# A change to a kernel

A Trainium2 kernel in raw Bass. Each change is traced through the code before it is run; then its result is given, and at the end why.

## The inputs

From the reference program:

~~~python
D_MODEL = 1024
BATCH = 1
SEQ = 512
DEPTH = 1
GRID_W = 64
CTX_LEN = 256
D_HYENA = 512
HYENA_ORDER = 2
FILTER_EMB = 33
FILTER_WIDTH = 64
FILTER_TARGET = 1e-2
FAST_DECAY_PCT = 0.3
SLOW_DECAY_PCT = 1.5
N_HEADS = 4
HEAD_DIM = 64
D_ATTN = N_HEADS * 2 * HEAD_DIM
ROPE_BASE = 10000.0
Q_BLOCK = 128
D_FF = ((8 * D_MODEL + 3 * 256 - 1) // (3 * 256)) * 256
EPS = 1e-6
OFF_Q = (HYENA_ORDER + 1) * D_HYENA
OFF_K = OFF_Q + D_ATTN
OFF_V = OFF_K + D_ATTN
OFF_G = OFF_V + D_ATTN
N_COLS = OFF_G + 2 * D_MODEL
DEPTH_2 = 2
N_MIXERS = 2
CHUNK = 128
GMLP_WIDTH = 2 * D_MODEL
GMLP_GROUPS = 8
GMLP_GROUP_DIM = GMLP_WIDTH // GMLP_GROUPS
FOX_HEAD_DIM = 64
FOX_HEADS = D_MODEL // FOX_HEAD_DIM
FOX_WIDTH = FOX_HEADS * FOX_HEAD_DIM
D_FF_2 = 4 * D_MODEL
N_GMLP = (DEPTH_2 + 1) // 2
N_FOX = DEPTH_2 // 2
RMS_EPS = 1e-6
LN_EPS = 1e-5
_drawn_inputs = setup_inputs
def setup_inputs(seed=0):
    out = dict(first_inputs(seed))
    for name, value in second_inputs(seed + 1).items():
        if name != "x":
            out[name + "_2"] = value
    return out
def setup_inputs(seed=0):
    import zlib
    import numpy as np
    out = dict(_drawn_inputs(seed))
    spreads = {}
    factors = {'g_mix_post': 2.955,
     'g_ffn_post': 3.081,
     'hy_conv_b': 8.0,
     'hy_f_b1': 3.416,
     'hy_f_b2': 2.826,
     'hy_f_freq': 8.0,
     'lambda_q1': 8.0,
     'lambda_k1': 8.0,
     'lambda_q2': 3.493,
     'att_subln_g': 4.174,
     'gmlp_ln_g_2': 7.426,
     'gmlp_ln_b_2': 7.322,
     'fox_q_g_2': 8.0,
     'fox_k_g_2': 8.0,
     'mix_norm_g_2': 3.221}
    for name, (base, spread) in spreads.items():
        noise = np.random.default_rng([zlib.crc32(name.encode()), seed]).standard_normal(out[name].shape)
        drawn = base * np.exp(spread * noise) if base else spread * noise
        out[name] = __import__('jax').numpy.asarray(drawn.astype(out[name].dtype))
    for name, factor in factors.items():
        out[name] = (out[name] * factor).astype(out[name].dtype)
    return out
~~~

## The kernel

This version passes the check below. Parts that the changes do not touch are left out, as marked.

~~~python
import math
from contextlib import ExitStack
import concourse.bass as bass
from concourse import mybir
F32 = mybir.dt.float32
F32R = mybir.dt.float32r
ALU = mybir.AluOpType
ACT = mybir.ActivationFunctionType
AX = mybir.AxisListType
P = 128
D = 1024
KD = D // P
L = 512
NT = L // P
CTX = 256
NKEY = L + CTX
KT = NKEY // P
HEADS = 4
HY = 512
HC = HY // P
FF = 2816
FC = FF // P
EPS = 1e-6
LN_EPS = 1e-5
LAM_INIT = 0.2
MAGIC = 12582912.0
RING = 4
ADA_T = 48
PHASES = [("hyena", 12, 12), ("qkv", 12, 12), ("mix", 24, 32), ("wout", 8, 8), ("gateup", 44, 44),
# ... lines 30 to 33 left out
TB, CB = {}, {}
_t, _c = 0, RING
for _n, _nt, _nc in PHASES:
    TB[_n], CB[_n] = _t, _c
    _t += _nt
    _c += _nc
TILES = _t
COLS, NCOLS = {}, 0
# ... lines 42 to 47 left out
NORMS = ["mix_pre", "ctx", "mix_post", "ffn_pre", "ffn_post", "g_mix", "mlp0", "fox", "mlp1"]
def build(nc, a):
    ctx = ExitStack()
    with ctx:
        def sb(name, shape, dt=F32):
            return ctx.enter_context(nc.sbuf_tensor(name, shape, dt))
        def sem(name):
            return ctx.enter_context(nc.semaphore(name))
        def overlay(start, specs):
            with ExitStack() as s:
                if start:
                    s.enter_context(nc.sbuf_tensor(f"gap_{specs[0][0]}", [P, start // 4], F32))
                return [s.enter_context(nc.sbuf_tensor(n, sh, dt)) for n, sh, dt in specs]
        KB = 1024
# ... lines 62 to 71 left out
        blk64 = sb("blk64", [P, P])
        ident = sb("ident", [P, P])
        rot = sb("rot", [P, P])
        cmask = sb("cmask", [P, P])
        acol = sb("acol", [P, 64])
        small = sb("small", [P, 96])
        zcol = sb("zcol", [P, 1])
        epsc = sb("epsc", [P, 2])
        sq = [sb(f"sq{i}", [P, L]) for i in range(2)]
        tmp = [sb(f"tmp{i}", [P, L]) for i in range(2)]
        std = sb("std", [P, L])
        rstd = sb("rstd", [P, L])
        HB = 0
        BIG = 32 * KB
        hh, hl = overlay(HB, [("h_hi", [P, KD, L], F32R), ("h_lo", [P, KD, L], F32R)])
# ... lines 87 to 120 left out
        (foh, fol, wf, lf, cpos, cneg, fsq, frs, qa, ka, fvT, fvn, fsg, fp, fpT) = overlay(BIG, [
            ("fo_hi", [P, KD, L], F32R), ("fo_lo", [P, KD, L], F32R), ("wf", [P, KD, 16], F32),
            ("lf", [16, 4, L], F32), ("cpos", [16, L], F32), ("cneg", [16, L], F32),
            ("fsq", [P, 2, L], F32), ("frs", [P, L], F32),
            ("qa", [66, 2, L], F32), ("ka", [66, 2, L], F32), ("fvT", [P, L], F32), ("fvn", [P, NT, P], F32),
            ("fsg", [P, L], F32), ("fp", [P, 2, L], F32), ("fpT", [P, NT, L], F32)])
        with ExitStack() as s:
            bank = [s.enter_context(nc.psum_tensor(f"bank{i}", [P, L], F32)) for i in range(8)]
        acc, aux = bank[0:4], bank[4:8]
        with ExitStack() as s:
            sc0, sc1, trT = (s.enter_context(nc.psum_tensor(n, [P, 2 * L], F32)) for n in ("scores0", "scores1", "weightsT"))
        scores = [sc0, sc1]
        w_landed = [sem(f"w_landed{i}") for i in range(RING)]
        w_hi, w_lo, w_used, ada_used, c_free = (sem(n) for n in ("w_hi", "w_lo", "w_used", "ada_used", "c_free"))
        d_cols, d_filt, d_dft, d_att, d_x, d_ws, d_wf, d_c, d_crow, d_out, d_filt2 = (sem(n) for n in (
            "d_cols", "d_filt", "d_dft", "d_att", "d_x", "d_ws", "d_wf", "d_c", "d_crow", "d_out", "d_filt2"))
# ... lines 137 to 147 left out
        x_rd = sem("x_rd")
# ... lines 149 to 162 left out
        x_sq, x_ss, x_std, x_rs, x_qk, x_vt, x_vtr, x_vn, x_sg, x_s, x_mk, x_mx, x_p, x_rc, x_pn, x_pt, x_pe, x_o, x_og, x_hi, x_lo = (
            sem(n) for n in ("x_sq", "x_ss", "x_std", "x_rs", "x_qk", "x_vt", "x_vtr", "x_vn", "x_sg", "x_s", "x_mk",
                             "x_mx", "x_p", "x_rc", "x_pn", "x_pt", "x_pe", "x_o", "x_og", "x_hi", "x_lo"))
        def col(name, k=0, n=1, rows=P):
            return cols[0:rows, COLS[name] + k:COLS[name] + k + n]
        ACOL = {"mix_pre": 0, "ctx": 8, "mix_post": 16, "ffn_pre": 24, "ffn_post": 32}
        def adac(part, k, which=0):
            m = (part * KD + k) * 2 + which
            return ada[:, m:m + 1]
# ... lines 172 to 184 left out
        PRE = [n for n in NORMS if n not in ("mix_post", "ffn_post")]
        POST = ["mix_post", "ffn_post"]
        TAIL = "dn1b"
        block = ctx.enter_context(nc.Block())
        @block.sync
        def _(sp):
            sp.dma_start(cols[:], a["cols"]).then_inc(d_cols, 16)
            sp.dma_start(zT[:], a["zT"]).then_inc(d_filt, 16)
            sp.dma_start(fw1[:], a["fw1"]).then_inc(d_filt, 16)
            sp.dma_start(fw2[:], a["fw2"]).then_inc(d_filt, 16)
            sp.dma_start(fw3[:], a["fw3"]).then_inc(d_filt2, 16)
            sp.dma_start(dec[:], a["decay"]).then_inc(d_filt2, 16)
            sp.dma_start(hb[:], a["hbias"]).then_inc(d_filt2, 16)
            sp.dma_start(C0[:], a["dft"][0]).then_inc(d_filt2, 16)
            sp.dma_start(S0[:], a["dft"][1]).then_inc(d_filt2, 16)
            for s in range(RING):
                sp.dma_start(raw[s][:], a["w"][s:s + 1].rearrange("o p k n -> p (o k) n")).then_inc(w_landed[s], 16)
            with sp.Fori(1, ADA_T // RING) as i:
                for s in range(RING):
                    sp.wait_ge(ada_used, i * RING + (s - RING + 1))
                    sp.dma_start(raw[s][:], a["w"][bass.ds(i * RING + s, 1)].rearrange("o p k n -> p (o k) n")).then_inc(w_landed[s], 16)
            for s in range(RING):
                sp.wait_ge(ada_used, ADA_T - RING + s + 1)
                sp.dma_start(raw[s][:], a["w"][ADA_T + s:ADA_T + s + 1].rearrange("o p k n -> p (o k) n")).then_inc(w_landed[s], 16)
            with sp.Fori(1, TILES // RING) as i:
                for s in range(RING):
                    sp.wait_ge(w_lo, i * RING + (s - RING + 1))
                    sp.dma_start(raw[s][:], a["w"][bass.ds(i * RING + (s + ADA_T), 1)].rearrange("o p k n -> p (o k) n")).then_inc(w_landed[s], 16)
        @block.gpsimd
        def _(g):
# ... lines 215 to 236 left out
        def _(act):
            A = nc.scalar.activation
# ... lines 239 to 242 left out
            def one(ap):
                return ap.rearrange("p (o n) -> p o n", o=1)
            def hi_split(v, s, first=False):
                act.wait_ge(w_landed[s], v * 4 + (16 * (ADA_T // RING) + 16 - 4 * s))
                if not first:
                    act.wait_ge(w_used, v - (RING - 1))
                A(whi[s][:], raw[s][:], ACT.Copy).then_inc(w_hi, 1)
            def norm_act(name):
                n = NORMS.index(name)
                act.wait_ge(nm_sum, n * KD + KD)
                W = norm_of(name)[5]
                A(std[:, 0:W], aux[3][:, 0:W], ACT.Sqrt, bias=epsc[:, 0:1]).then_inc(nm_std, 1)
            def norm_apply_act(name):
                n = PRE.index(name)
                _, _, sh, hi_, _, W = norm_of(name)
                for k in range(KD):
                    act.wait_ge(nm_tmp, n * KD + k + 1)
                    A(hi_[:, k, :], tmp[k % 2][:, 0:W], ACT.Identity, bias=sh(k)).then_inc(h_hi, 1)
# ... lines 261 to 303 left out
            def v_natural(h):
                act.wait_ge(v_tr, h + 1)
                A(vN[:, h, 0:4, :], aux[2][:].rearrange("p (t n) -> p t n", t=4), ACT.Copy)
                A(vN[:, h, 4:6, :], aux[3][:, 0:CTX].rearrange("p (t n) -> p t n", t=2), ACT.Copy).then_inc(v_nat, 1)
# ... lines 308 to 411 left out
            def mlp_up(i, base, nbase):
                for s in range(RING):
                    v = i * RING + (base + s)
                    hi_split(v + 2, (s + 2) % RING)
                    act.wait_ge(w_used, v + 1)
                    A(sq[s % 2][:], acc[s][:], ACT.Relu).then_inc(c_free, 1)
                    act.wait_ge(m_rsq, i * RING + (nbase + s + 1))
                    A(mh[:, bass.ds(i * 4 + s, 1), :], tmp[s % 2][:].rearrange("p (o n) -> p o n", o=1), ACT.Copy).then_inc(m_rhi, 1)
            def mlp(layer, last):
                for half in range(2):
                    n = layer * 2 + half
                    with act.Fori(0, 4) as i:
                        mlp_up(i, TB[f"up{layer}{'ab'[half]}"], n * 16)
                    b = TB[f"dn{layer}{'ab'[half]}"]
                    for v in range(b, b + 16):
                        if v + 2 < TILES:
                            hi_split(v + 2, (v + 2) % RING)
# ... lines 429 to 432 left out
            norm_apply_act("fox")
            act.dma_start(wf[:], a["wf"]).then_inc(d_wf, 16)
            act.wait_ge(x_fl, 1)
            A(lf[:, 0, :], aux[0][0:16, :], ACT.Identity, bias=col("b_f", rows=16)).then_inc(x_lf, 1)
            act.wait_ge(x_lf, 1)
            A(lf[:, 1, :], lf[:, 0, :], ACT.Abs).then_inc(x_lf, 1)
            act.wait_ge(x_lf, 2)
            A(lf[:, 2, :], lf[:, 1, :], ACT.Exp, scale=-1.0).then_inc(x_lf, 1)
            act.wait_ge(x_lf, 3)
            A(lf[:, 1, :], lf[:, 2, :], ACT.Ln, bias=ones[0:16, 0:1]).then_inc(x_lf, 1)
            act.wait_ge(x_c, 2)
            act.dma_start(a["scratch"][0], cpos[:]).then_inc(d_c, 16)
            act.dma_start(a["scratch"][1], cneg[:]).then_inc(d_c, 16)
            act.wait_ge(d_c, 32)
            act.wait_ge(x_ini, 2)
            with act.Fori(0, 8) as i:
                for e in range(2):
                    act.dma_start(qa[65:66, e, :], a["scratch"][0, bass.ds(i * 2 + e, 1), :]).then_inc(d_crow, 16)
                    act.dma_start(ka[64:65, e, :], a["scratch"][1, bass.ds(i * 2 + e, 1), :]).then_inc(d_crow, 16)
                for s in range(RING):
                    v = i * RING + (TB["fox"] + s)
                    hi_split(v + 2, (s + 2) % RING)
                    act.wait_ge(w_used, v + 1)
                    if s < 2:
                        A(fsq[:, s, :], acc[s][:], ACT.Square).then_inc(x_sq, 1)
                        act.wait_ge(x_ss, i * 2 + (s + 1))
                        act.wait_ge(x_rs, i * 2 + s) if s else None
                        A(std[:], aux[3][:], ACT.Sqrt, bias=epsc[:, 0:1]).then_inc(x_std, 1)
                    elif s == 2:
                        A(fvT[:], acc[2][:], ACT.Copy).then_inc(x_vt, 1)
                        act.wait_ge(x_vtr, i + 1)
                        A(fvn[:], aux[3][:].rearrange("p (t n) -> p t n", t=NT), ACT.Copy).then_inc(x_vn, 1)
                    else:
                        A(fsg[:], acc[3][:], ACT.Sigmoid).then_inc(x_sg, 1)
                for e in range(2):
                    for qi in range(NT):
                        n = e * 4 + qi
                        W = (qi + 1) * P
                        act.wait_ge(x_mx, i * 8 + (n + 1))
                        A(fp[:, qi % 2, 0:W], aux[qi % 2][:, 0:W], ACT.Exp, bias=small[:, 40 + n:41 + n],
                          accum_out=small[:, 48 + n:49 + n]).then_inc(x_p, 1)
                        act.wait_ge(x_pt, i * 8 + (n + 1))
                        if qi == 0 and e == 1:
                            act.wait_ge(x_o, i * 2 + 1)
                        A(fpT[:, 0:qi + 1, qi * P:(qi + 1) * P], aux[2][:, 0:W].rearrange("p (t n) -> p t n", n=P), ACT.Copy).then_inc(x_pe, 1)
                act.wait_ge(x_og, i + 2)
                A(foh[:, bass.ds(i, 1), :], tmp[0][:].rearrange("p (o n) -> p o n", o=1), ACT.Copy).then_inc(x_hi, 1)
# ... lines 480 to 484 left out
            for k in range(KD):
                act.wait_ge(c_free, CB["dn1b"] + k + 1)
                act.dma_start(a["out"][:, k, :], xT[:, k, :]).then_inc(d_out, 16)
            act.wait_ge(d_out, 16 * KD)
        @block.tensor
        def _(pe):
            mm = nc.tensor.matmul
            def tile(v, s, bank_, xh, xl, blocks=8, start=True, stop=True, last=True, first_block=0, free=None):
                pe.wait_ge(w_lo, v + 1)
                if free is not None:
                    pe.wait_ge(c_free, free)
                for k in range(blocks):
                    b = first_block + k
                    m1 = mm(bank_, whi[s][:, b, :], xh[k], start=start and k == 0, stop=False)
                    mm(bank_, whi[s][:, b, :], xl[k], start=False, stop=False)
                    m1 = mm(bank_, wlo[s][:, b, :], xh[k], start=False, stop=stop and k == blocks - 1)
                if last:
                    m1.then_inc(w_used, 1)
            def chunks(t, n0, n1):
                return [t[:, k, :] for k in range(n0, n1)]
            def norm_pe(name):
                n = NORMS.index(name)
                W = norm_of(name)[5]
                for k in range(KD):
                    pe.wait_ge(nm_sq, n * KD + k + 1)
                    mm(aux[3][:, 0:W], ones_d[:], sq[k % 2][:, 0:W], start=k == 0, stop=k == KD - 1).then_inc(nm_sum, 1)
            H = (chunks(hh, 0, KD), chunks(hl, 0, KD))
            pe.wait_ge(d_filt, 48)
# ... lines 513 to 585 left out
            def rotate(u):
                pe.wait_ge(c_free, CB["qkv"] + u + 1)
                if u:
                    pe.wait_ge(q_done, u)
                mm(aux[2][:], rot[:], qe[:, u % 2, 0:L], start=True, stop=True).then_inc(q_rot, 1)
            def v_transposes(h):
                pe.wait_ge(c_free, CB["qkv"] + h + 9)
                pe.wait_ge(kv_ev, h + 5)
                if h == 0:
                    pe.wait_ge(q_done, 8)
                else:
                    pe.wait_ge(v_nat, h)
                for t in range(KT):
                    b = aux[2] if t < 4 else aux[3]
                    m1 = nc.tensor.transpose(b[:, (t % 4) * P:(t % 4 + 1) * P], qe[:, h % 2, t * P:(t + 1) * P], ident[:])
                m1.then_inc(v_tr, 1)
# ... lines 602 to 623 left out
                def score(qi):
                    for m in range(2):
                        n = (h * NT + qi) * 2 + m
                        if n >= 2:
                            pe.wait_ge(a_p, n - 1)
                        r = slice(64 * m, 64 * m + 64)
                        mm(scores[m][:, 0:L], qT[r, h, qi * P:(qi + 1) * P], kT[r, h, 0:L], start=True, stop=True)
                        mm(scores[m][:, L:NKEY], qT[r, h, qi * P:(qi + 1) * P], kT[r, h, L:NKEY], start=True, stop=True).then_inc(a_s, 1)
                def weights_t(qi):
                    n = h * NT + qi
                    pe.wait_ge(a_cm, n + 1)
                    if n:
                        pe.wait_ge(a_ev, n)
                    for t in range(KT):
                        m1 = nc.tensor.transpose(trT[:, t * P:(t + 1) * P], pp[:, qi % 2, 0, t * P:(t + 1) * P], ident[:])
                    m1.then_inc(a_tr, 1)
# ... lines 640 to 688 left out
            def g_in(first):
                with pe.Fori(0, 4) as i:
                    for s in range(4):
                        tile(i * 4 + (TB["g_in"] + first + s), s, acc[s][:], *H, free=i * 4 + (CB["g_in"] + first + s - 3))
# ... lines 693 to 704 left out
            def spatial(c):
                pe.wait_ge(gvn, c + 1)
                if c >= 4:
                    pe.wait_ge(gta, c - 3)
                for t in range(NT):
                    m1 = mm(acc[c % 4][:, t * P:(t + 1) * P], vn[:, c % 2, t * P:(t + 1) * P], wsT[:, c // 2, :], start=True, stop=True)
                m1.then_inc(gsp, 1)
# ... lines 712 to 723 left out
            def wide(name, xh, xl):
                with pe.Fori(0, 2) as i:
                    for cc in range(4):
                        for part in range(2):
                            tile(i * 8 + (TB[name] + 2 * cc + part), (2 * cc + part) % 4, acc[cc][:], chunks(xh, 8 * part, 8 * part + 8),
                                 chunks(xl, 8 * part, 8 * part + 8), start=part == 0, stop=part == 1,
                                 free=i * 4 + (CB[name] + cc - 3) if part == 0 else None)
            wide("g_out", ghi, glo)
            def mlp(layer):
                for half in range(2):
                    up, dn = f"up{layer}{'ab'[half]}", f"dn{layer}{'ab'[half]}"
                    pe.wait_ge(c_free, CB[up])
                    with pe.Fori(0, 4) as i:
                        for s in range(4):
                            tile(i * 4 + (TB[up] + s), s, acc[s][:], *H, free=i * 4 + (CB[up] + s - 3))
                    pe.wait_ge(c_free, CB[dn])
                    pe.wait_ge(m_rlo, 16 * (layer * 2 + half + 1))
                    wide(dn, mh, ml)
            norm_pe("mlp0")
# ... lines 743 to 745 left out
            pe.wait_ge(h_lo, 6 * KD)
            pe.wait_ge(d_wf, 16)
            for part in (hh, hl):
                for k in range(KD):
                    m1 = mm(aux[0][0:16, :], wf[:, k, :], part[:, k, :].bitcast(F32), start=part is hh and k == 0, stop=part is hl and k == KD - 1)
            m1.then_inc(x_fl, 1)
            pe.wait_ge(c_free, CB["fox"])
            pe.wait_ge(x_lf, 1)
            with pe.Fori(0, 8) as i:
                def project(s):
                    tile(i * 4 + (TB["fox"] + s), s, acc[s][:], *H, free=i * 4 + (CB["fox"] + s - 3))
                project(0)
                for s in range(2):
                    project(s + 1)
                    pe.wait_ge(x_sq, i * 2 + (s + 1))
                    if s == 0:
                        pe.wait_ge(x_og, i + 1)
                    else:
                        pe.wait_ge(x_std, i * 2 + 1)
                    mm(aux[3][:], blk64[:], fsq[:, s, :], start=True, stop=True).then_inc(x_ss, 1)
                project(3)
                pe.wait_ge(x_vt, i + 1)
                pe.wait_ge(x_std, i * 2 + 2)
                for t in range(NT):
                    m1 = nc.tensor.transpose(aux[3][:, t * P:(t + 1) * P], fvT[:, t * P:(t + 1) * P], ident[:])
                m1.then_inc(x_vtr, 1)
                pe.wait_ge(x_qk, i * 2 + 2)
                pe.wait_ge(d_crow, i * 64 + 64)
                def score(n):
                    e, qi = n // 4, n % 4
                    pe.wait_ge(x_p, i * 8 + (n + 7 if False else n - 1)) if n >= 2 else None
                    mm(aux[qi % 2][:, 0:(qi + 1) * P], qa[:, e, qi * P:(qi + 1) * P], ka[:, e, 0:(qi + 1) * P],
                       start=True, stop=True).then_inc(x_s, 1)
                def weights_t(n):
                    e, qi = n // 4, n % 4
                    pe.wait_ge(x_pn, i * 8 + (n + 1))
                    if n:
                        pe.wait_ge(x_pe, i * 8 + n)
                    for t in range(qi + 1):
                        m1 = nc.tensor.transpose(aux[2][:, t * P:(t + 1) * P], fp[:, qi % 2, t * P:(t + 1) * P], ident[:])
                    m1.then_inc(x_pt, 1)
                def out(e):
                    pe.wait_ge(x_pe, i * 8 + (4 * e + 4))
                    if e == 0:
                        pe.wait_ge(x_vn, i + 1)
                    r = slice(64 * e, 64 * e + 64)
                    for t in range(NT):
                        m1 = mm(aux[3][r, t * P:L], fvn[:, t, r], fpT[:, t, t * P:L], start=t == 0, stop=t == NT - 1)
                    m1.then_inc(x_o, 1)
                for n in range(8):
                    score(n)
                    if n:
                        weights_t(n - 1)
                    if n == 4:
                        out(0)
                weights_t(7)
                out(1)
            pe.wait_ge(c_free, CB["fox_out"])
            pe.wait_ge(x_lo, KD)
            with pe.Fori(0, 2) as i:
                for s in range(4):
# ... lines 807 to 811 left out
        def _(v):
            V = nc.vector
            TT = V.tensor_tensor
            STT = V.scalar_tensor_tensor
            step = [0]
            def then(ins):
                step[0] += 1
                ins.then_inc(v_step, 1)
                v.wait_ge(v_step, step[0])
            def one(ap):
                return ap.rearrange("p (o n) -> p o n", o=1)
            def norm_dve(name):
                n = NORMS.index(name)
                src, W = norm_of(name)[0], norm_of(name)[5]
                for k in range(KD):
                    if k >= 2:
                        v.wait_ge(nm_sum, n * KD + k - 1)
                    TT(sq[k % 2][:, 0:W], src[:, k, 0:W], src[:, k, 0:W], ALU.mult).then_inc(nm_sq, 1)
                v.wait_ge(nm_std, n + 1)
                then(V.reciprocal(rstd[:, 0:W], std[:, 0:W]))
            def norm_apply(name):
                n = PRE.index(name)
                src, g, sh, hi_, lo_, W = norm_of(name)
                def lo_of(k):
                    v.wait_ge(h_hi, n * KD + k + 1)
                    STT(out=lo_[:, k, :], in0=tmp[k % 2][:, 0:W], scalar=sh(k), in1=hi_[:, k, :].bitcast(F32), op0=ALU.add,
                        op1=ALU.subtract).then_inc(h_lo, 1)
                for k in range(KD):
                    if k >= 2:
                        lo_of(k - 2)
                        v.wait_ge(h_lo, n * KD + k - 1)
                    STT(out=tmp[k % 2][:, 0:W], in0=src[:, k, :], scalar=g(k), in1=rstd[:, 0:W], op0=ALU.mult, op1=ALU.mult).then_inc(nm_tmp, 1)
                lo_of(KD - 2)
                lo_of(KD - 1)
                v.wait_ge(h_lo, n * KD + KD)
            def residual(name):
                src, g = norm_of(name)[0:2]
                for k in range(KD):
                    then(STT(out=tmp[k % 2][:], in0=src[:, k, :], scalar=g(k), in1=rstd[:], op0=ALU.mult, op1=ALU.mult))
                    m1 = TT(xT[:, k, :], xT[:, k, :], tmp[k % 2][:], ALU.add)
                    if k == KD - 1:
                        then(m1)
# ... lines 854 to 911 left out
            def z_lo(c):
                v.wait_ge(hy_zhi, c + 1)
                TT(zlo[:, c, :], tmp[c % 2][:], zhi[:, c, :].bitcast(F32), ALU.subtract).then_inc(hy_zlo, 1)
# ... lines 915 to 983 left out
            def evacuate(name, dst, n_tiles, add=False):
                with v.Fori(0, 2) as i:
                    for s in range(4):
                        v.wait_ge(w_used, i * (4 * n_tiles) + (TB[name] + n_tiles * (s + 1)))
                        d = dst[:, bass.ds(i * 4 + s, 1), :]
                        if add:
                            TT(d, one(acc[s][:]), d, ALU.add).then_inc(c_free, 1)
                        else:
                            V.tensor_copy(d, one(acc[s][:])).then_inc(c_free, 1)
                v.wait_ge(c_free, CB[name] + 8)
# ... lines 994 to 1019 left out
            def g_lo(c):
                v.wait_ge(ghis, c + 1)
                TT(glo[:, c, :], gt[:, c % 2, 1, :], ghi[:, c, :].bitcast(F32), ALU.subtract).then_inc(glos, 1)
            for c in range(16):
# ... lines 1024 to 1026 left out
                TT(gt[:, c % 2, 0, :].rearrange("p (t n) -> p t n", n=P), acc[c % 4][:].rearrange("p (t n) -> p t n", n=P),
                   bsb[:, c // 2:c // 2 + 1, :].to_broadcast([P, NT, P]), ALU.add).then_inc(gta, 1)
                v.wait_ge(gta, c + 1)
                TT(gt[:, c % 2, 1, :], gt[:, c % 2, 0, :], guT[:, c, :], ALU.mult).then_inc(gtm, 1)
# ... lines 1031 to 1035 left out
            def mlp(layer):
                for half in range(2):
                    n = 16 * (layer * 2 + half)
                    with v.Fori(0, 4) as i:
                        for s in range(4):
                            v.wait_ge(c_free, i * 4 + (CB[f"up{layer}{'ab'[half]}"] + s + 1))
                            TT(tmp[s % 2][:], sq[s % 2][:], sq[s % 2][:], ALU.mult).then_inc(m_rsq, 1)
                            v.wait_ge(m_rhi, i * 4 + (n + s + 1))
                            TT(ml[:, bass.ds(i * 4 + s, 1), :], one(tmp[s % 2][:]), mh[:, bass.ds(i * 4 + s, 1), :].bitcast(F32),
                               ALU.subtract).then_inc(m_rlo, 1)
                    evacuate(f"dn{layer}{'ab'[half]}", xT, 2, add=True)
            mlp(0)
            V.memset(qa[64:66, :, :], 1.0).then_inc(x_ini, 1)
            V.memset(ka[64:66, :, :], 1.0).then_inc(x_ini, 1)
            norm_dve("fox")
            norm_apply("fox")
            v.wait_ge(x_lf, 4)
            then(V.memset(lf[:, 2, :], 1.0))
            then(STT(out=lf[:, 3, :], in0=lf[:, 0, :], scalar=0.0, in1=lf[:, 1, :], op0=ALU.min, op1=ALU.subtract))
            V.tensor_tensor_scan(cpos[:], lf[:, 2, :], lf[:, 3, :], 0.0, ALU.mult, ALU.add).then_inc(x_c, 1)
            v.wait_ge(x_c, 1)
            V.tensor_scalar(cneg[:], cpos[:], -1.0, None, ALU.mult).then_inc(x_c, 1)
            v.wait_ge(x_c, 2)
            V.memset(tmp[1][:, 0:1], 0.0).then_inc(x_og, 1)
            with v.Fori(0, 8) as i:
                for s in range(2):
                    v.wait_ge(x_std, i * 2 + (s + 1))
                    if s:
                        v.wait_ge(x_qk, i * 2 + 1)
                    V.reciprocal(frs[:], std[:]).then_inc(x_rs, 1)
                    v.wait_ge(x_rs, i * 2 + (s + 1))
                    if s:
                        v.wait_ge(x_sg, i + 1)
                    dst = (qa, ka)[s]
                    for e in range(2):
                        r = slice(64 * e, 64 * e + 64)
                        g_ = small[r, 7:8] if s == 0 else cols[r, COLS["k_g"]:COLS["k_g"] + 1]
                        m1 = STT(out=dst[0:64, e, :], in0=acc[s][r, :], scalar=g_, in1=frs[r, :], op0=ALU.mult, op1=ALU.mult)
                    m1.then_inc(x_qk, 1)
                v.wait_ge(x_qk, i * 2 + 2)
                V.memset(tmp[1][:, 0:1], 0.0).then_inc(c_free, 4)
                for n in range(8):
                    e, qi = n // 4, n % 4
                    W = (qi + 1) * P
                    b = aux[qi % 2]
                    v.wait_ge(x_s, i * 8 + (n + 1))
                    TT(b[:, qi * P:W], b[:, qi * P:W], cmask[:], ALU.add).then_inc(x_mk, 1)
                    v.wait_ge(x_mk, i * 8 + (n + 1))
                    V.reduce_max(small[:, 56 + n:57 + n], b[:, 0:W], AX.X).then_inc(x_rc, 1)
                    v.wait_ge(x_rc, i * 8 + (n + 1))
                    V.tensor_scalar(small[:, 40 + n:41 + n], small[:, 56 + n:57 + n], -1.0, None, ALU.mult).then_inc(x_mx, 1)
                    v.wait_ge(x_p, i * 8 + (n + 1))
                    V.reciprocal(small[:, 64 + n:65 + n], small[:, 48 + n:49 + n]).then_inc(x_rd, 1)
                    v.wait_ge(x_rd, i * 8 + (n + 1))
                    V.tensor_scalar(fp[:, qi % 2, 0:W], fp[:, qi % 2, 0:W], small[:, 64 + n:65 + n], None, ALU.mult).then_inc(x_pn, 1)
                v.wait_ge(x_o, i * 2 + 2)
                TT(tmp[0][:], aux[3][:], fsg[:], ALU.mult).then_inc(x_og, 1)
                v.wait_ge(x_hi, i + 1)
                TT(fol[:, bass.ds(i, 1), :], one(tmp[0][:]), foh[:, bass.ds(i, 1), :].bitcast(F32), ALU.subtract).then_inc(x_lo, 1)
# ... lines 1095 to 1124 left out
    cmask = np.where(d[:, None] >= d[None, :], 0.0, -1e30)
    out = {"dft": dft, "zT": z, "decay": dec, "rope": rope, "rot": rot, "cmask": cmask, "ident": np.eye(P)}
    return {n: np.ascontiguousarray(x.astype(np.float32)) for n, x in out.items()}
def _blocks(np, w):
    k, m = w.shape
    return w.reshape(k // P, P, m // P, P).transpose(2, 1, 0, 3)
# ... lines 1131 to 1136 left out
    fox = _blocks(np, x["fox_w_in_2"][0][:, :4096])
# ... lines 1138 to 1158 left out
    def wide(name, m):
        b = ADA_T + TB[name]
        w[b:b + 16:2] = m[:, :, :8]
        w[b + 1:b + 16:2] = m[:, :, 8:]
# ... lines 1163 to 1165 left out
        for half in range(2):
# ... lines 1167 to 1175 left out
    def put(name, v, off=0, rows=P):
        v = np.asarray(v).reshape(-1, rows).T
        cols[:rows, COLS[name] + off:COLS[name] + off + v.shape[1]] = v
# ... lines 1179 to 1201 left out
    def chunked(m):
        return np.ascontiguousarray(m.T.reshape(-1, P, m.shape[0]).transpose(1, 0, 2))
# ... lines 1204 to 1211 left out
def kernel(**inputs):
# ... lines 1213 to 1219 left out
    for n, v in arrays.items():
        given[f"in_{n}"] = np.ascontiguousarray(v)
        args[n] = nc.dram_tensor(f"in_{n}", v.shape, F32, kind="ExternalInput").ap()
    args["scratch"] = nc.dram_tensor("scratch", (2, 16, L), F32, kind="Internal").ap()
    args["out"] = nc.dram_tensor("out", (P, KD, L), F32, kind="ExternalOutput").ap()
# ... lines 1225 to 1228 left out
~~~

## The check

Each version is built for the chip and then run in the instruction-level simulator with its race detector on. The run must end, and the outputs must be finite and agree with the reference within bounds. A version can fail by a data race, a semaphore race, a deadlock, NaN or inf, wrong values, a read of memory that it has not written, or a refusal by the build. The simulator fills memory that was never written with NaN and refuses most reads of bytes that still belong to an earlier tile.

## Change 1, to the kernel above

~~~diff
--- before.py
+++ after.py
@@ -118,12 +118,12 @@
             ("vn", [P, 2, L], F32), ("gt", [P, 2, 2, L], F32), ("lmean", [P, L], F32), ("lrs", [P, L], F32)])
         (glo,) = overlay(BIG, [("gate_lo", [P, 16, L], F32R)])
         mh, ml, = overlay(BIG, [("mlp_hi", [P, 16, L], F32R), ("mlp_lo", [P, 16, L], F32R)])
-        (foh, fol, wf, lf, cpos, cneg, fsq, frs, qa, ka, fvT, fvn, fsg, fp, fpT) = overlay(BIG, [
+        foh, fol, wf, fsq, frs, qa, ka, fvT, fvn, fsg, fp, fog, fpT = overlay(BIG, [
             ("fo_hi", [P, KD, L], F32R), ("fo_lo", [P, KD, L], F32R), ("wf", [P, KD, 16], F32),
-            ("lf", [16, 4, L], F32), ("cpos", [16, L], F32), ("cneg", [16, L], F32),
             ("fsq", [P, 2, L], F32), ("frs", [P, L], F32),
-            ("qa", [66, 2, L], F32), ("ka", [66, 2, L], F32), ("fvT", [P, L], F32), ("fvn", [P, NT, P], F32),
-            ("fsg", [P, L], F32), ("fp", [P, 2, L], F32), ("fpT", [P, NT, L], F32)])
+            ("qa", [66, 2, 2, L], F32), ("ka", [66, 2, 2, L], F32), ("fvT", [P, L], F32), ("fvn", [P, 2, NT, P], F32),
+            ("fsg", [P, 2, L], F32), ("fp", [P, 2, L], F32), ("fog", [P, L], F32), ("fpT", [P, 2, NT, L], F32)])
+        lf, cpos, cneg = overlay(BIG + 76 * KB, [("lf", [16, 4, L], F32), ("cpos", [16, L], F32), ("cneg", [16, L], F32)])
         with ExitStack() as s:
             bank = [s.enter_context(nc.psum_tensor(f"bank{i}", [P, L], F32)) for i in range(8)]
         acc, aux = bank[0:4], bank[4:8]
@@ -145,7 +145,7 @@
         hy_u, hy_pw, hy_y, hy_inv, hy_yd, hy_z, hy_zhi, hy_zlo = (sem(n) for n in (
             "hy_u", "hy_pw", "hy_y", "hy_inv", "hy_yd", "hy_z", "hy_zhi", "hy_zlo"))
         v_step = sem("v_step")
-        x_rd = sem("x_rd")
+        x_sg = sem("x_sg")
         kv_ev, q_rot, q_done, v_tr, v_nat = (sem(n) for n in (
             "kv_ev", "q_rot", "q_done", "v_tr", "v_nat"))
         a_s, a_mx, a_p, a_cm, a_tr, a_ev, a_o, a_sq, a_ss, a_std, a_tmp, a_hi, a_lo, a_ch = (sem(n) for n in (
@@ -160,9 +160,9 @@
         m_r, m_rsq, m_rhi, m_rlo, m_dn = (sem(n) for n in ("m_relu", "m_rsq", "m_rhi", "m_rlo", "m_dn"))
         x_fl, x_lf, x_c, x_ini = (sem(n) for n in ("x_fl", "x_lf", "x_c", "x_ini"))
         x_lfv = sem("x_lfv")
-        x_sq, x_ss, x_std, x_rs, x_qk, x_vt, x_vtr, x_vn, x_sg, x_s, x_mk, x_mx, x_p, x_rc, x_pn, x_pt, x_pe, x_o, x_og, x_hi, x_lo = (
-            sem(n) for n in ("x_sq", "x_ss", "x_std", "x_rs", "x_qk", "x_vt", "x_vtr", "x_vn", "x_sg", "x_s", "x_mk",
-                             "x_mx", "x_p", "x_rc", "x_pn", "x_pt", "x_pe", "x_o", "x_og", "x_hi", "x_lo"))
+        x_sq, x_ss, x_std, x_rs, x_qk, x_vt, x_vtr, x_vn, x_gt, x_s, x_mk, x_mx, x_p, x_rc, x_rd, x_pn, x_pt, x_pe, x_o, x_og, x_hi, x_lo = (
+            sem(n) for n in ("x_sq", "x_ss", "x_std", "x_rs", "x_qk", "x_vt", "x_vtr", "x_vn", "x_gt", "x_s", "x_mk",
+                             "x_mx", "x_p", "x_rc", "x_rd", "x_pn", "x_pt", "x_pe", "x_o", "x_og", "x_hi", "x_lo"))
         def col(name, k=0, n=1, rows=P):
             return cols[0:rows, COLS[name] + k:COLS[name] + k + n]
         ACOL = {"mix_pre": 0, "ctx": 8, "mix_post": 16, "ffn_pre": 24, "ffn_post": 32}
@@ -182,6 +182,13 @@
                 return ff_out, (lambda k: acol[:, 32 + k:33 + k]), None, None, None, L
             g, o = {"g_mix": ("mixn", 0), "mlp0": ("mlpn", 0), "fox": ("mixn", 8), "mlp1": ("mlpn", 8)}[name]
             return xT, (lambda k: col(g, o + k)), (lambda k: zcol[:, 0:1]), hh, hl, L
+        def fox_steps(engine, step):
+            step(0, None, 0)
+            step(1, 0, 1)
+            with engine.Fori(0, 3) as j:
+                step(j * 2 + 2, j * 2 + 1, 0)
+                step(j * 2 + 3, j * 2 + 2, 1)
+            step(None, 7, 0)
         PRE = [n for n in NORMS if n not in ("mix_post", "ffn_post")]
         POST = ["mix_post", "ffn_post"]
         TAIL = "dn1b"
@@ -445,38 +452,56 @@
             act.dma_start(a["scratch"][1], cneg[:]).then_inc(d_c, 16)
             act.wait_ge(d_c, 32)
             act.wait_ge(x_ini, 2)
-            with act.Fori(0, 8) as i:
-                for e in range(2):
-                    act.dma_start(qa[65:66, e, :], a["scratch"][0, bass.ds(i * 2 + e, 1), :]).then_inc(d_crow, 16)
-                    act.dma_start(ka[64:65, e, :], a["scratch"][1, bass.ds(i * 2 + e, 1), :]).then_inc(d_crow, 16)
-                for s in range(RING):
-                    v = i * RING + (TB["fox"] + s)
-                    hi_split(v + 2, (s + 2) % RING)
-                    act.wait_ge(w_used, v + 1)
-                    if s < 2:
-                        A(fsq[:, s, :], acc[s][:], ACT.Square).then_inc(x_sq, 1)
-                        act.wait_ge(x_ss, i * 2 + (s + 1))
-                        act.wait_ge(x_rs, i * 2 + s) if s else None
-                        A(std[:], aux[3][:], ACT.Sqrt, bias=epsc[:, 0:1]).then_inc(x_std, 1)
-                    elif s == 2:
-                        A(fvT[:], acc[2][:], ACT.Copy).then_inc(x_vt, 1)
-                        act.wait_ge(x_vtr, i + 1)
-                        A(fvn[:], aux[3][:].rearrange("p (t n) -> p t n", t=NT), ACT.Copy).then_inc(x_vn, 1)
-                    else:
-                        A(fsg[:], acc[3][:], ACT.Sigmoid).then_inc(x_sg, 1)
-                for e in range(2):
-                    for qi in range(NT):
-                        n = e * 4 + qi
+            def fox_act(g, a_, par):
+                if g is not None:
+                    v0 = g * RING + TB["fox"]
+                    for e in range(2):
+                        act.dma_start(qa[65:66, par, e, :], a["scratch"][0, one_of(g * 2 + e), :]).then_inc(d_crow, 16)
+                        act.dma_start(ka[64:65, par, e, :], a["scratch"][1, one_of(g * 2 + e), :]).then_inc(d_crow, 16)
+                def weights_out(n):
+                    e, qi = n // 4, n % 4
+                    act.wait_ge(x_pt, a_ * 8 + (n + 1))
+                    A(fpT[:, e, 0:qi + 1, qi * P:(qi + 1) * P], aux[2][:, 0:(qi + 1) * P].rearrange("p (t n) -> p t n", n=P), ACT.Copy).then_inc(x_pe, 1)
+                for n in range(8):
+                    if g is not None and n % 2 == 0:
+                        hi_split(v0 + (n // 2 + 2), (n // 2 + 2) % RING)
+                    if a_ is not None and n:
+                        weights_out(n - 1)
+                    if a_ is not None:
+                        e, qi = n // 4, n % 4
                         W = (qi + 1) * P
-                        act.wait_ge(x_mx, i * 8 + (n + 1))
+                        act.wait_ge(x_mx, a_ * 8 + (n + 1))
                         A(fp[:, qi % 2, 0:W], aux[qi % 2][:, 0:W], ACT.Exp, bias=small[:, 40 + n:41 + n],
                           accum_out=small[:, 48 + n:49 + n]).then_inc(x_p, 1)
-                        act.wait_ge(x_pt, i * 8 + (n + 1))
-                        if qi == 0 and e == 1:
-                            act.wait_ge(x_o, i * 2 + 1)
-                        A(fpT[:, 0:qi + 1, qi * P:(qi + 1) * P], aux[2][:, 0:W].rearrange("p (t n) -> p t n", n=P), ACT.Copy).then_inc(x_pe, 1)
-                act.wait_ge(x_og, i + 2)
-                A(foh[:, bass.ds(i, 1), :], tmp[0][:].rearrange("p (o n) -> p o n", o=1), ACT.Copy).then_inc(x_hi, 1)
+                    if n == 0 and a_ is not None and not (isinstance(a_, int) and a_ == 0):
+                        act.wait_ge(x_og, a_ * 2)
+                        A(foh[:, one_of(a_ - 1), :], one(fog[:]), ACT.Copy).then_inc(x_hi, 1)
+                    if g is None:
+                        continue
+                    if n in (2, 4):
+                        s = n // 2 - 1
+                        act.wait_ge(w_used, v0 + (s + 1))
+                        A(fsq[:, s, :], acc[s][:], ACT.Square).then_inc(x_sq, 1)
+                    if n == 5:
+                        for s in range(2):
+                            act.wait_ge(x_ss, g * 2 + (s + 1))
+                            A((std, rstd)[s][:], (aux[3], acc[3])[s][:], ACT.Sqrt, bias=epsc[:, 0:1]).then_inc(x_std, 1)
+                    if n == 6:
+                        act.wait_ge(w_used, v0 + 3)
+                        A(fvT[:], acc[2][:], ACT.Copy).then_inc(x_vt, 1)
+                    if n == 7:
+                        act.wait_ge(x_vtr, g + 1)
+                        A(fvn[:, par, :, :], aux[3][:].rearrange("p (t n) -> p t n", t=NT), ACT.Copy).then_inc(x_vn, 1)
+                if a_ is not None:
+                    weights_out(7)
+                if g is not None:
+                    act.wait_ge(w_used, v0 + 4)
+                    A(fsg[:, par, :], acc[3][:], ACT.Exp, scale=-1.0).then_inc(x_gt, 1)
+            def one_of(index):
+                return bass.ds(index, 1)
+            fox_steps(act, fox_act)
+            act.wait_ge(x_og, 16)
+            A(foh[:, 7, :], fog[:], ACT.Copy).then_inc(x_hi, 1)
             for v in range(TB["fox_out"], TB["fox_out"] + 8):
                 hi_split(v + 2, (v + 2) % RING)
             norm_act("mlp1")
@@ -751,55 +776,72 @@
             m1.then_inc(x_fl, 1)
             pe.wait_ge(c_free, CB["fox"])
             pe.wait_ge(x_lf, 1)
-            with pe.Fori(0, 8) as i:
-                def project(s):
-                    tile(i * 4 + (TB["fox"] + s), s, acc[s][:], *H, free=i * 4 + (CB["fox"] + s - 3))
-                project(0)
-                for s in range(2):
-                    project(s + 1)
-                    pe.wait_ge(x_sq, i * 2 + (s + 1))
-                    if s == 0:
-                        pe.wait_ge(x_og, i + 1)
-                    else:
-                        pe.wait_ge(x_std, i * 2 + 1)
-                    mm(aux[3][:], blk64[:], fsq[:, s, :], start=True, stop=True).then_inc(x_ss, 1)
-                project(3)
-                pe.wait_ge(x_vt, i + 1)
-                pe.wait_ge(x_std, i * 2 + 2)
-                for t in range(NT):
-                    m1 = nc.tensor.transpose(aux[3][:, t * P:(t + 1) * P], fvT[:, t * P:(t + 1) * P], ident[:])
-                m1.then_inc(x_vtr, 1)
-                pe.wait_ge(x_qk, i * 2 + 2)
-                pe.wait_ge(d_crow, i * 64 + 64)
+            def fox_pe(g, a_, par):
+                ap_ = 1 - par
+                def half(n):
+                    s, part = n // 2, n % 2
+                    if part == 0 and not (isinstance(g, int) and g == 0):
+                        freed, count = ((x_qk, g * 2 - 1), (x_qk, g * 2), (x_vt, g), (x_gt, g))[s]
+                        pe.wait_ge(freed, count)
+                    if n == 6:
+                        pe.wait_ge(x_std, g * 2 + 2)
+                    tile(g * RING + (TB["fox"] + s), s, acc[s][:], chunks(hh, 4 * part, 4 * part + 4), chunks(hl, 4 * part, 4 * part + 4),
+                         blocks=4, first_block=4 * part, start=part == 0, stop=part == 1, last=part == 1)
                 def score(n):
                     e, qi = n // 4, n % 4
-                    pe.wait_ge(x_p, i * 8 + (n + 7 if False else n - 1)) if n >= 2 else None
-                    mm(aux[qi % 2][:, 0:(qi + 1) * P], qa[:, e, qi * P:(qi + 1) * P], ka[:, e, 0:(qi + 1) * P],
+                    if n == 0:
+                        pe.wait_ge(x_qk, a_ * 2 + 2)
+                        pe.wait_ge(d_crow, a_ * 64 + 64)
+                    if n >= 2:
+                        pe.wait_ge(x_p, a_ * 8 + (n - 1))
+                    mm(aux[qi % 2][:, 0:(qi + 1) * P], qa[:, ap_, e, qi * P:(qi + 1) * P], ka[:, ap_, e, 0:(qi + 1) * P],
                        start=True, stop=True).then_inc(x_s, 1)
                 def weights_t(n):
                     e, qi = n // 4, n % 4
-                    pe.wait_ge(x_pn, i * 8 + (n + 1))
+                    pe.wait_ge(x_pn, a_ * 8 + (n + 1))
                     if n:
-                        pe.wait_ge(x_pe, i * 8 + n)
+                        pe.wait_ge(x_pe, a_ * 8 + n)
                     for t in range(qi + 1):
                         m1 = nc.tensor.transpose(aux[2][:, t * P:(t + 1) * P], fp[:, qi % 2, t * P:(t + 1) * P], ident[:])
                     m1.then_inc(x_pt, 1)
                 def out(e):
-                    pe.wait_ge(x_pe, i * 8 + (4 * e + 4))
-                    if e == 0:
-                        pe.wait_ge(x_vn, i + 1)
+                    pe.wait_ge(x_pe, a_ * 8 + (4 * e + 4))
+                    if g is not None:
+                        pe.wait_ge(x_std, g * 2 + 1) if e == 0 else pe.wait_ge(x_vn, g + 1)
                     r = slice(64 * e, 64 * e + 64)
                     for t in range(NT):
-                        m1 = mm(aux[3][r, t * P:L], fvn[:, t, r], fpT[:, t, t * P:L], start=t == 0, stop=t == NT - 1)
+                        m1 = mm(aux[3][r, t * P:L], fvn[:, ap_, t, r], fpT[:, e, t, t * P:L], start=t == 0, stop=t == NT - 1)
                     m1.then_inc(x_o, 1)
                 for n in range(8):
-                    score(n)
-                    if n:
+                    if a_ is not None:
+                        score(n)
+                    if g is not None:
+                        half(n)
+                    if a_ is not None and n:
                         weights_t(n - 1)
-                    if n == 4:
+                    if n == 4 and g is not None:
+                        if a_ is not None and not (isinstance(a_, int) and a_ == 0):
+                            pe.wait_ge(x_og, a_ * 2)
+                        if not (isinstance(g, int) and g == 0):
+                            pe.wait_ge(x_gt, g)
+                        for s in range(2):
+                            pe.wait_ge(x_sq, g * 2 + (s + 1))
+                            mm((aux[3], acc[3])[s][:], blk64[:], fsq[:, s, :], start=True, stop=True).then_inc(x_ss, 1)
+                    if n == 5 and a_ is not None:
                         out(0)
-                weights_t(7)
-                out(1)
+                    if n == 6 and g is not None:
+                        pe.wait_ge(x_vt, g + 1)
+                        if a_ is not None:
+                            pe.wait_ge(x_og, a_ * 2 + 1)
+                        else:
+                            pe.wait_ge(x_std, g * 2 + 2)
+                        for t in range(NT):
+                            m1 = nc.tensor.transpose(aux[3][:, t * P:(t + 1) * P], fvT[:, t * P:(t + 1) * P], ident[:])
+                        m1.then_inc(x_vtr, 1)
+                if a_ is not None:
+                    weights_t(7)
+                    out(1)
+            fox_steps(pe, fox_pe)
             pe.wait_ge(c_free, CB["fox_out"])
             pe.wait_ge(x_lo, KD)
             with pe.Fori(0, 2) as i:
@@ -1056,42 +1098,58 @@
             v.wait_ge(x_c, 1)
             V.tensor_scalar(cneg[:], cpos[:], -1.0, None, ALU.mult).then_inc(x_c, 1)
             v.wait_ge(x_c, 2)
-            V.memset(tmp[1][:, 0:1], 0.0).then_inc(x_og, 1)
-            with v.Fori(0, 8) as i:
-                for s in range(2):
-                    v.wait_ge(x_std, i * 2 + (s + 1))
-                    if s:
-                        v.wait_ge(x_qk, i * 2 + 1)
-                    V.reciprocal(frs[:], std[:]).then_inc(x_rs, 1)
-                    v.wait_ge(x_rs, i * 2 + (s + 1))
-                    if s:
-                        v.wait_ge(x_sg, i + 1)
-                    dst = (qa, ka)[s]
+            def fox_dve(g, a_, par):
+                ap_ = 1 - par
+                def head_out(e):
+                    v.wait_ge(x_o, a_ * 2 + (e + 1))
+                    r = slice(64 * e, 64 * e + 64)
+                    TT(fog[r, :], aux[3][r, :], fsg[r, ap_, :], ALU.mult).then_inc(x_og, 1)
+                def normalize(s):
+                    rs = (std, rstd)[s]
+                    v.wait_ge(x_std, g * 2 + (s + 1))
+                    V.reciprocal(frs[:], rs[:]).then_inc(x_rs, 1)
+                    v.wait_ge(x_rs, g * 2 + (s + 1))
                     for e in range(2):
                         r = slice(64 * e, 64 * e + 64)
                         g_ = small[r, 7:8] if s == 0 else cols[r, COLS["k_g"]:COLS["k_g"] + 1]
-                        m1 = STT(out=dst[0:64, e, :], in0=acc[s][r, :], scalar=g_, in1=frs[r, :], op0=ALU.mult, op1=ALU.mult)
+                        m1 = STT(out=(qa, ka)[s][0:64, par, e, :], in0=acc[s][r, :], scalar=g_, in1=frs[r, :], op0=ALU.mult, op1=ALU.mult)
                     m1.then_inc(x_qk, 1)
-                v.wait_ge(x_qk, i * 2 + 2)
-                V.memset(tmp[1][:, 0:1], 0.0).then_inc(c_free, 4)
+                    v.wait_ge(x_qk, g * 2 + (s + 1))
                 for n in range(8):
-                    e, qi = n // 4, n % 4
-                    W = (qi + 1) * P
-                    b = aux[qi % 2]
-                    v.wait_ge(x_s, i * 8 + (n + 1))
-                    TT(b[:, qi * P:W], b[:, qi * P:W], cmask[:], ALU.add).then_inc(x_mk, 1)
-                    v.wait_ge(x_mk, i * 8 + (n + 1))
-                    V.reduce_max(small[:, 56 + n:57 + n], b[:, 0:W], AX.X).then_inc(x_rc, 1)
-                    v.wait_ge(x_rc, i * 8 + (n + 1))
-                    V.tensor_scalar(small[:, 40 + n:41 + n], small[:, 56 + n:57 + n], -1.0, None, ALU.mult).then_inc(x_mx, 1)
-                    v.wait_ge(x_p, i * 8 + (n + 1))
-                    V.reciprocal(small[:, 64 + n:65 + n], small[:, 48 + n:49 + n]).then_inc(x_rd, 1)
-                    v.wait_ge(x_rd, i * 8 + (n + 1))
-                    V.tensor_scalar(fp[:, qi % 2, 0:W], fp[:, qi % 2, 0:W], small[:, 64 + n:65 + n], None, ALU.mult).then_inc(x_pn, 1)
-                v.wait_ge(x_o, i * 2 + 2)
-                TT(tmp[0][:], aux[3][:], fsg[:], ALU.mult).then_inc(x_og, 1)
-                v.wait_ge(x_hi, i + 1)
-                TT(fol[:, bass.ds(i, 1), :], one(tmp[0][:]), foh[:, bass.ds(i, 1), :].bitcast(F32), ALU.subtract).then_inc(x_lo, 1)
+                    if a_ is not None:
+                        e, qi = n // 4, n % 4
+                        W = (qi + 1) * P
+                        b = aux[qi % 2]
+                        v.wait_ge(x_s, a_ * 8 + (n + 1))
+                        TT(b[:, qi * P:W], b[:, qi * P:W], cmask[:], ALU.add).then_inc(x_mk, 1)
+                        v.wait_ge(x_mk, a_ * 8 + (n + 1))
+                        V.reduce_max(small[:, 56 + n:57 + n], b[:, 0:W], AX.X).then_inc(x_rc, 1)
+                        v.wait_ge(x_rc, a_ * 8 + (n + 1))
+                        V.tensor_scalar(small[:, 40 + n:41 + n], small[:, 56 + n:57 + n], -1.0, None, ALU.mult).then_inc(x_mx, 1)
+                        if n == 1 and not (isinstance(a_, int) and a_ == 0):
+                            v.wait_ge(x_hi, a_)
+                            TT(fol[:, bass.ds(a_ - 1, 1), :], one(fog[:]), foh[:, bass.ds(a_ - 1, 1), :].bitcast(F32), ALU.subtract).then_inc(x_lo, 1)
+                        if n == 2:
+                            v.wait_ge(x_gt, a_ + 1)
+                            V.tensor_scalar(fsg[:, ap_, :], fsg[:, ap_, :], 1.0, None, ALU.add).then_inc(x_sg, 1)
+                            v.wait_ge(x_sg, a_ + 1)
+                            V.reciprocal(fsg[:, ap_, :], fsg[:, ap_, :])
+                        if n == 7:
+                            head_out(0)
+                    if g is not None and n in (5, 6):
+                        normalize(n - 5)
+                    if a_ is not None:
+                        v.wait_ge(x_p, a_ * 8 + (n + 1))
+                        V.reciprocal(small[:, 64 + n:65 + n], small[:, 48 + n:49 + n]).then_inc(x_rd, 1)
+                        v.wait_ge(x_rd, a_ * 8 + (n + 1))
+                        V.tensor_scalar(fp[:, qi % 2, 0:W], fp[:, qi % 2, 0:W], small[:, 64 + n:65 + n], None, ALU.mult).then_inc(x_pn, 1)
+                if a_ is not None:
+                    head_out(1)
+            fox_steps(v, fox_dve)
+            v.wait_ge(x_hi, 8)
+            TT(fol[:, 7, :], fog[:], foh[:, 7, :].bitcast(F32), ALU.subtract).then_inc(x_lo, 1)
+            v.wait_ge(x_lo, 8)
+            V.memset(tmp[1][:, 0:1], 0.0).then_inc(c_free, 32)
             evacuate("fox_out", xT, 1, add=True)
             norm_dve("mlp1")
             norm_apply("mlp1")
~~~

### Trace

1. The hunks, in order.
- Overlay at `BIG`: `qa`, `ka`, `fvn`, `fsg` gain a parity axis, `fpT` a head axis. `fog` is new. `lf`, `cpos`, `cneg` move to `BIG + 76 * KB`.
- Semaphores: `x_gt` is new; `x_rd` and `x_sg` swap declarations.
- `fox_steps`: steps (g, a_, par) = (0, None, 0), (1, 0, 1), six looped steps, (None, 7, 0).
- ACT: four `d_crow` DMAs per step into parity `par`, Sqrt from `aux[3]`/`acc[3]` into `std`/`rstd`, gate by Exp on `x_gt`, `foh` from `fog`.
- PE: projections in halves between scores, sums of squares into `aux[3]` and `acc[3]` at n = 4, `out(0)` at n = 5, V transposes at n = 6.
- DVE: `normalize` at n = 5, 6, `head_out(0)` at n = 7. The opening `x_og` memset is removed. One `c_free` increment of 32 at the end.

2. Layout, in KiB from `BIG`: `foh` 0–16, `fol` 16–32, `wf` –32.5, `fsq` –36.5, `frs` –38.5, `qa` –46.5, `ka` –54.5, `fvT` –56.5, `fvn` –60.5, `fsg` –64.5, `fp` –68.5, `fog` –70.5, `fpT` –86.5. `lf`, `cpos`, `cneg` take 76–88, against an old end of 76.5. The other allocations are partly left out, so the SBUF total cannot be formed.

3. Does the alias of `lf`/`cpos`/`cneg` with `fpT` collide? DVE's last reads of `lf` and `cpos` precede `x_c` = 2. ACT waits `x_c, 2`, issues the two scratch DMAs, then `act.wait_ge(d_c, 32)`. Every `fpT` write is an ACT copy after that line, which closes it.

4. Operands. `TT(fog[r, :], aux[3][r, :], fsg[r, ap_, :], ...)` has one PSUM input and one SBUF input, fp32, starting at partition 0 or 64. The second blk64 matmul writes one whole bank, `acc[3]`, with `start=True`. The memsets `qa[64:66, :, :]` and `ka[64:66, :, :]` cover both parities, and `act.wait_ge(x_ini, 2)` precedes the row DMAs. All of these are legal and written before use.

5. Step (0, None, 0) by hand, v0 = `TB["fox"]`.
- ACT issues four DMAs, worth 64 on `d_crow`.
- `hi_split(v0+2)` needs `w_used` v0−1, and `hi_split(v0+3)` needs v0; both are met.
- Square of `acc[0]` waits v0+1 (`half(1)`), Square of `acc[1]` waits v0+2 (`half(3)`).
- PE at n = 4 waits `x_sq` 1, 2 and gives `x_ss` 1, 2. `pe.wait_ge(c_free, CB["fox"])` freed `acc[3]`.
- ACT's Sqrt overwrites `rstd`. Its last readers in `norm_apply("fox")` are behind `pe.wait_ge(h_lo, 6 * KD)`, which precedes `x_ss`.
- `half(6)` waits `x_std` 2 before overwriting `acc[3]`. The transposes into `aux[3]` wait `x_vt` 1 and `x_std` 2.
- ACT gives `x_vn` 1, then `x_gt` 1 after `w_used` v0+4. DVE gives `x_qk` 1, 2.

The step runs to its end with no open access.

6. Start of step (1, 0, 1): can `pe.wait_ge(d_crow, a_ * 64 + 64)`, value 64, be met by the wrong DMAs? The old loop issued trip i+1's DMAs after `act.wait_ge(x_og, i + 2)`, which lay behind PE's `d_crow` wait of trip i. That chain went with the removed block.

Now `fox_act(1, 0, 1)` opens with four more DMAs on `d_crow`, straight after the gate Exp of step 0. ACT's waits between the two batches are on `w_landed`, `w_used` ≤ v0+4, `x_ss`, and `x_vtr`. None of them follows a `d_crow` wait, because step 0 has `a_` None and never calls `score`. PE's first `d_crow` wait is in `score(0)` of step 1, after `half(7)`, the matmul that released ACT.

So eight DMAs, 128 in all, are unordered against a wait for 64. The Trainium skill, "DMA: Bandwidth & Descriptors", states that completion is not FIFO per issuing engine. It also states that the sequencer writes 16 − k at once, so a later DMA can fill a shared count. The wait can therefore be met by parity-1 increments while rows 64 and 65 of parity 0 have not landed. No printed line closes this, and it sits at n = 0 of step 1.

7. Step 1, n = 0 to 5.
- `half(0)` waits `x_qk` 1, `half(2)` `x_qk` 2, `half(4)` `x_vt` 1: the readers of `acc[0..2]` are done.
- `score(n)` waits `x_p` n−1 for its `aux` bank. The Exp into `fp[:, qi % 2]` follows `weights_out(n-1)`, whose `x_pt` n covers the transposes of n−2.
- DVE at n = 2 waits `x_gt` 1, already given.
- The n = 4 sums wait `x_gt` 1 and `x_sq` 3, 4. ACT's second Square needs `x_pt` 4 and `x_mx` 5, from `weights_t(3)` and `score(4)`, both earlier on PE.
- The new `std` and `rstd` writes are behind `x_qk` 2 through `half(2)` and `x_ss`.
- `out(0)` waits `x_pe` 4 and `x_std` 3. That Sqrt needs `x_pt` 5 and `x_mx` 6, from `weights_t(4)` and `score(5)`, issued before `out(0)`. `x_o` becomes 1.

Everything advances.

8. Step 1, n = 6: is `pe.wait_ge(x_og, a_ * 2 + 1)`, value 1, reachable? With the memset gone, the only increment of `x_og` is the TT in `head_out`. `head_out(0)` is called under `if n == 7`, after `v.wait_ge(x_s, a_ * 8 + (n + 1))`, value 8. `x_s` stands at 7 after `score(6)`. `score(7)` is issued in PE's n = 7 pass, after the blocked wait. PE waits for DVE and DVE waits for PE, so `x_og` stays 0. ACT stops at `x_mx` 8. This cycle holds on every schedule that reaches n = 6 of step 1.

9. Remaining places, briefly. Looped steps repeat both findings: `d_crow` 128 against the DMAs of g = 2, and `x_og` 3 at a_ = 1. In the tail, `x_og` would total 16, `x_hi` and `x_lo` 8 (seven in the steps, one after), matching `act.wait_ge(x_og, 16)` and `pe.wait_ge(x_lo, KD)`. `c_free` gains 32 as before (8 × 4). None of this is reached.

10. Weighing. Two faults stand, and the version will not pass. The deadlock of step 8 is certain once n = 6 of step 1 is reached. The `d_crow` fault of step 6 lies six passes earlier, at n = 0. Actual stale data there depends on timing, but the missing order between the second batch's increments and the wait for 64 is present on every schedule, and the race detector is on. The forecast is a semaphore race on `d_crow` first, with the `x_og`/`x_s` deadlock next if that race goes unreported.

Verdict before the run: it fails with a semaphore race (chance of passing: 1 in 100).

### Result

The version failed with a semaphore race.

~~~text
SemaphoreRace: PE (I-6759) waits for semaphore $117 d_crow >= 64, which can be met by Activation (I-1770) (incremented it to 16), Activation (I-1771) (incremented it to 32), Activation (I-1772) (incremented it to 48), Activation (I-1773) (incremented it to 64) and also by Activation (I-1800) (incremented it to 80), Activation (I-1801) (incremented it to 96), Activation (I-1802) (incremented it to 112), Activation (I-1803) (incremented it to 128): on hardware the wait may pass after either.
~~~

## Trying a fix

Step 6 found it: PE I-6759 is `score(0)`'s wait for 64, I-1770 to I-1773 the g = 0 row DMAs, I-1800 to I-1803 those of g = 1. ACT must see batch `a_` complete before issuing the next. Step 8's deadlock is mended too: `head_out(0)` moves to n = 6.

~~~diff
--- before.py
+++ after.py
@@ -456,4 +456,6 @@
                 if g is not None:
                     v0 = g * RING + TB["fox"]
+                    if a_ is not None:
+                        act.wait_ge(d_crow, a_ * 64 + 64)
                     for e in range(2):
                         act.dma_start(qa[65:66, par, e, :], a["scratch"][0, one_of(g * 2 + e), :]).then_inc(d_crow, 16)
@@ -1135,5 +1137,5 @@
                             v.wait_ge(x_sg, a_ + 1)
                             V.reciprocal(fsg[:, ap_, :], fsg[:, ap_, :])
-                        if n == 7:
+                        if n == 6:
                             head_out(0)
                     if g is not None and n in (5, 6):
~~~

Each new batch's increments now follow the increments that PE's wait counts, and those DMAs need no later instruction. `head_out(0)` needs only `x_s` 7 and `out(0)` of PE's n = 5 pass, so `x_og` reaches `a_ * 2 + 1` before the transposes. Totals of 16, 8 and 8 stay, and no space is added. The risk is an ordering fault in the looped steps, not yet reached by a run, or a left-out line. Chance of passing: 85 in 100.

The patched version passed the check.

The run confirms that both faults of the trace, the race and the deadlock, are gone; it was not made on a chip, and neither hunk ran alone. The first hunk cures the race: an increment ordered after those that PE's wait counted cannot stand in for them. "ACT must see batch `a_` complete" is too strong: issuing the DMAs behind `x_mx` of n = 0, or one semaphore per parity, would also do. The added wait gives up having two row batches in flight.

## Why change 1 failed

The race is decided by a rule in the Trainium skill, "DMA: Bandwidth & Descriptors": two DMAs in flight on one semaphore can fill each other's count. In the kernel before the change, `act.wait_ge(x_og, i + 2)` held the next batch until PE had passed its `d_crow` wait. On hardware the values could be wrong: `score` could read parity-0 rows of `qa` and `ka` before they land (not run).

The second fault has its own rule: a wait can end only if its increment does not itself need an instruction queued behind that wait. Here PE's wait for `x_og` at n = 6 stood in front of `score(7)`, which DVE awaited before `head_out(0)`.

The trace in hindsight. The forecast was right, and step 6 decided it. One line of step 8 is false: ACT would stop in `weights_out(6)` at `x_pt` 7, not at `x_mx` 8, since `weights_t(6)` is issued in PE's n = 7 pass, behind the blocked wait; the cycle between PE and DVE stands. That cycle was never run by itself, since the race stopped the check first; the patched version's move of `head_out(0)` to n = 6 agrees with it. The result settles step 10's doubt on whether the race would be reported, and step 2's open SBUF total: the build accepted it. Step 5 relied on counts of `w_used`, `c_free` and `h_lo` from left-out lines.

To carry over. When a loop is software-pipelined so that the next trip's DMAs are issued before the consumer has waited for the current ones, check that each in-flight buffer has its own DMA semaphore, or that a wait holds the next batch behind the consumer's wait or behind the completion of the current batch.
